# A change to a kernel

A Trainium2 kernel in Tile for eight cores. Each change is traced through the code before it is run; then its result is given, and at the end why.

## The reference

~~~python
import jax, jax.numpy as jnp
from jax import lax
import numpy as np
D_MODEL = 1024
BATCH = 1
SEQ = 1024
DEPTH = 2
N_A = DEPTH // 2
N_B = DEPTH - N_A
CHUNK = 64
LEFT_CHUNKS = 8
BAND = (LEFT_CHUNKS + 1) * CHUNK
PAD = LEFT_CHUNKS * CHUNK
D_RNN = D_MODEL
LRU_BLOCKS = 8
LRU_BW = D_RNN // LRU_BLOCKS
CONV_W = 4
LRU_C = 8.0
N_HEADS = 16
HEAD_DIM = D_MODEL // N_HEADS
MAX_REL = 2 * CHUNK
MIN_REL = -(CHUNK - 1)
NREL = MAX_REL - MIN_REL + 1
D_FF = 4 * D_MODEL
EPS = 1e-6
kernel_name = 'yoco_rglru_chunk_relbias_hybrid'
def rmsnorm(x, g):
    xf = x.astype(jnp.float32)
    y = xf * lax.rsqrt(jnp.mean(xf * xf, axis=-1, keepdims=True) + EPS)
    return (y * g.astype(jnp.float32)).astype(x.dtype)
def causal_depthwise_conv(x, w, b):
    s = x.shape[1]
    xp = jnp.pad(x, ((0, 0), (CONV_W - 1, 0), (0, 0)))
    out = b + xp[:, 0:s] * w[0]
    for k in range(1, CONV_W):
        out = out + xp[:, k:k + s] * w[k]
    return out
def rg_lru(x, w_gate, b_gate, lam):
    bsz, s, _ = x.shape
    xf = x.astype(jnp.float32)
    xb = xf.reshape(bsz, s, LRU_BLOCKS, LRU_BW)
    g = jnp.einsum('bsnd,nde->bsne', xb, w_gate.astype(jnp.float32)) + b_gate.astype(jnp.float32)
    r = jax.nn.sigmoid(g[..., :LRU_BW]).reshape(bsz, s, D_RNN)
    i = jax.nn.sigmoid(g[..., LRU_BW:]).reshape(bsz, s, D_RNN)
    log_a = -LRU_C * r * jax.nn.softplus(-lam.astype(jnp.float32))
    a = jnp.exp(log_a)
    b = jnp.sqrt(-jnp.expm1(2.0 * log_a)) * (i * xf)
    def combine(left, right):
        a1, b1 = left
        a2, b2 = right
        return a1 * a2, a2 * b1 + b2
    _, h = lax.associative_scan(combine, (a, b), axis=1)
    return h.astype(x.dtype)
def recurrent_block(x, w_in, conv_w, conv_b, w_gate, b_gate, lam, w_out):
    u = x @ w_in
    gate, rec = u[..., :D_RNN], u[..., D_RNN:]
    rec = causal_depthwise_conv(rec, conv_w, conv_b)
    h = rg_lru(rec, w_gate, b_gate, lam)
    return (jax.nn.gelu(gate) * h) @ w_out
def shared_kv(x, kv_norm, w_kv, k_norm):
    bsz, s, _ = x.shape
    h = rmsnorm(x, kv_norm)
    kv = (h @ w_kv).reshape(bsz, s, 2, N_HEADS, HEAD_DIM)
    k = rmsnorm(kv[:, :, 0], k_norm)
    v = kv[:, :, 1]
    k = jnp.pad(k.transpose(0, 2, 1, 3), ((0, 0), (0, 0), (PAD, 0), (0, 0)))
    v = jnp.pad(v.transpose(0, 2, 1, 3), ((0, 0), (0, 0), (PAD, 0), (0, 0)))
    return k, v
def chunk_band_attention(q, k_pad, v_pad, rel_bias):
    bsz, s = q.shape[:2]
    nc = s // CHUNK
    qc = q.reshape(bsz, nc, CHUNK, N_HEADS, HEAD_DIM).transpose(1, 0, 3, 2, 4)
    qi = jnp.arange(CHUNK)[:, None]
    kj = jnp.arange(BAND)[None, :]
    dist = qi + PAD - kj
    idx = jnp.clip(dist, MIN_REL, MAX_REL) - MIN_REL
    bias = rel_bias.astype(jnp.float32)[:, idx]
    scale = HEAD_DIM ** -0.5
    def one_chunk(args):
        c, qb = args
        kb = lax.dynamic_slice_in_dim(k_pad, c * CHUNK, BAND, axis=2)
        vb = lax.dynamic_slice_in_dim(v_pad, c * CHUNK, BAND, axis=2)
        sc = jnp.einsum('bhqd,bhkd->bhqk', qb, kb).astype(jnp.float32) * scale + bias
        valid = (c * CHUNK - PAD + jnp.arange(BAND)) >= 0
        sc = jnp.where(valid, sc, -jnp.inf)
        p = jax.nn.softmax(sc, axis=-1).astype(vb.dtype)
        return jnp.einsum('bhqk,bhkd->bhqd', p, vb)
    o = lax.map(one_chunk, (jnp.arange(nc), qc))
    return o.transpose(1, 0, 3, 2, 4).reshape(bsz, s, N_HEADS * HEAD_DIM)
def sqrelu_mlp(x, w_up, w_down):
    return jnp.square(jax.nn.relu(x @ w_up)) @ w_down
def setup_float32(seed: int = 0) -> dict:
    key = jax.random.key(0)
    ks = jax.random.split(key, 24)
    f32 = jnp.float32
    def nrm(k, shape, fan_in):
        return jax.random.normal(k, shape, f32) * (fan_in ** -0.5)
    def gain(k, shape):
        return 1.0 + 0.05 * jax.random.normal(k, shape, f32)
    x = jax.random.normal(ks[0], (BATCH, SEQ, D_MODEL), f32)
    a_norm = gain(ks[1], (N_A, D_MODEL))
    a_w_in = nrm(ks[2], (N_A, D_MODEL, 2 * D_RNN), D_MODEL)
    a_conv_w = nrm(ks[3], (N_A, CONV_W, D_RNN), CONV_W)
    a_conv_b = 0.01 * jax.random.normal(ks[4], (N_A, D_RNN), f32)
    a_w_gate = nrm(ks[5], (N_A, LRU_BLOCKS, LRU_BW, 2 * LRU_BW), LRU_BW)
    a_b_gate = 0.01 * jax.random.normal(ks[6], (N_A, LRU_BLOCKS, 2 * LRU_BW), f32)
    u = jax.random.uniform(ks[7], (N_A, D_RNN), f32, 0.9, 0.999)
    base = u ** (1.0 / LRU_C)
    a_lambda = jnp.log(base) - jnp.log1p(-base)
    a_w_out = nrm(ks[8], (N_A, D_RNN, D_MODEL), D_RNN)
    kv_norm = gain(ks[9], (D_MODEL,))
    w_kv = nrm(ks[10], (D_MODEL, 2 * N_HEADS * HEAD_DIM), D_MODEL)
    k_norm = gain(ks[11], (HEAD_DIM,))
    b_norm = gain(ks[12], (N_B, D_MODEL))
    b_w_q = nrm(ks[13], (N_B, D_MODEL, N_HEADS * HEAD_DIM), D_MODEL)
    b_q_norm = gain(ks[14], (N_B, HEAD_DIM))
    b_rel_bias = 0.1 * jax.random.normal(ks[15], (N_B, N_HEADS, NREL), f32)
    b_w_o = nrm(ks[16], (N_B, N_HEADS * HEAD_DIM, D_MODEL), N_HEADS * HEAD_DIM)
    mlp_norm = gain(ks[17], (DEPTH, D_MODEL))
    w_up = nrm(ks[18], (DEPTH, D_MODEL, D_FF), D_MODEL)
    w_down = nrm(ks[19], (DEPTH, D_FF, D_MODEL), D_FF)
    return {'x': x, 'a_norm': a_norm, 'a_w_in': a_w_in, 'a_conv_w': a_conv_w,
            'a_conv_b': a_conv_b, 'a_w_gate': a_w_gate, 'a_b_gate': a_b_gate,
            'a_lambda': a_lambda, 'a_w_out': a_w_out, 'kv_norm': kv_norm, 'w_kv': w_kv,
            'k_norm': k_norm, 'b_norm': b_norm, 'b_w_q': b_w_q, 'b_q_norm': b_q_norm,
            'b_rel_bias': b_rel_bias, 'b_w_o': b_w_o, 'mlp_norm': mlp_norm,
            'w_up': w_up, 'w_down': w_down}
def reference_float32(x, a_norm, a_w_in, a_conv_w, a_conv_b, a_w_gate, a_b_gate, a_lambda,
              a_w_out, kv_norm, w_kv, k_norm, b_norm, b_w_q, b_q_norm, b_rel_bias,
              b_w_o, mlp_norm, w_up, w_down):
    bsz, s, _ = x.shape
    h = x
    k_pad = None
    v_pad = None
    for l in range(DEPTH):
        if l < N_A:
            h = h + recurrent_block(rmsnorm(h, a_norm[l]), a_w_in[l], a_conv_w[l], a_conv_b[l],
                                    a_w_gate[l], a_b_gate[l], a_lambda[l], a_w_out[l])
        else:
            if l == N_A:
                k_pad, v_pad = shared_kv(h, kv_norm, w_kv, k_norm)
            j = l - N_A
            q = (rmsnorm(h, b_norm[j]) @ b_w_q[j]).reshape(bsz, s, N_HEADS, HEAD_DIM)
            q = rmsnorm(q, b_q_norm[j])
            o = chunk_band_attention(q, k_pad, v_pad, b_rel_bias[j])
            h = h + o @ b_w_o[j]
        h = h + sqrelu_mlp(rmsnorm(h, mlp_norm[l]), w_up[l], w_down[l])
    return h
_drawn_inputs = setup_float32
def setup_float32(seed=0):
    import zlib
    import numpy as np
    out = dict(_drawn_inputs(seed))
    spreads = {}
    factors = {'a_b_gate': 8.0,
     'kv_norm': 5.237,
     'k_norm': 8.0,
     'b_norm': 8.0,
     'b_q_norm': 8.0,
     'b_rel_bias': 8.0}
    for name, (base, spread) in spreads.items():
        noise = np.random.default_rng([zlib.crc32(name.encode()), seed]).standard_normal(out[name].shape)
        drawn = base * np.exp(spread * noise) if base else spread * noise
        out[name] = __import__('jax').numpy.asarray(drawn.astype(out[name].dtype))
    for name, factor in factors.items():
        out[name] = (out[name] * factor).astype(out[name].dtype)
    return out
def setup_inputs():
    return {k: jnp.asarray(v).astype(jnp.bfloat16) for k, v in setup_float32(0).items()}
def reference(**inputs):
    out = reference_float32(**{k: v.astype(jnp.float32) for k, v in inputs.items()})
    return jax.tree.map(lambda v: v.astype(jnp.bfloat16), out)
~~~

## The kernel

This version passes the check below. Parts that the changes do not touch are left out, as marked.

~~~python
import numpy as np
# ... lines 2 to 7 stand in the diff
ACTF = mybir.ActivationFunctionType
ALU = mybir.AluOpType
AX = mybir.AxisListType
ET = mybir.EngineType
ALL = ("core_a", "core_b", "hbm")
# ... lines 13 to 24 stand in the diff
        "a_conv_b": (None, ALL),
        "a_w_gate": (None, ALL, None, None),
        "a_b_gate": (None, ALL, None),
        "a_lambda": (None, ALL),
        "b_rel_bias": (None, ALL, None),
        "w_up": (None, None, "hbm"),
        "w_down": (None, "hbm", None),
    }
def kernel(tc: tile.TileContext, ins: dict, outs: list) -> None:
    nc = tc.nc
    out = outs[0]
    V, S, G, T, Y = nc.vector, nc.scalar, nc.gpsimd, nc.tensor, nc.sync
# ... lines 37 to 46 left out
    ):
        def mm1(name="mm1", dt=F32, n=512):
            return ps.tile([128, n], dt, name=name, tag="mm1")
        def mm2(name="mm2"):
            return pb.tile([128, 1024], F32, name=name, tag="mm2")
        ghT = act.tile([128, 8, 128], F16, name="ghT")
        xAB0 = act.tile([128, 2, NK, 128], F16, name="xAB0")
        xAB1 = act.tile([128, 2, NK, 128], F16, name="xAB1")
        prt0 = act.tile([128, 2, 512], F16, name="prt0")
        prt1 = act.tile([128, 2, 512], F16, name="prt1")
        k_all = act.tile([128, 8, 128], F16, name="k_all")
# ... lines 58 to 65 stand in the diff
        pa = pa_cm.__enter__()
        win = pa.tile([128, 2, NK, 128], BF16, name="win")
        w_in = ins["a_w_in"][0].rearrange("(k p) (h n) -> p h k n", p=128, h=2)
        prowA = cst.tile([8, 128], BF16, name="prowA")
        prowC = cst.tile([8, 128], BF16, name="prowC")
        prow2 = cst.tile([34, 128], BF16, name="prow2")
        eye = cst.tile([128, 128], F16, name="eye")
        wg = pa.tile([128, 256], BF16, name="wg")
        rb = cst.tile([2, 192], BF16, name="rb")
# ... lines 75 to 85 left out
        G.dma_start(out=eye[:], in_=eye_d[:, :])
        G.dma_start(out=prowA[:], in_=rows_of("a_norm"))
        spid = S.partition_id()
        S.dma_start(out=win[:, 1, :, :], in_=w_in[:, 1, :, bass.ds(spid * 128, 128)])
        row = 0
        for name in ("a_conv_w", "a_conv_b", "a_b_gate", "a_lambda"):
            v = rows_of(name)
            G.dma_start(out=prowC[row:row + v.shape[0], :], in_=v)
            row += v.shape[0]
        G.dma_start(out=wg[:], in_=ins["a_w_gate"][0, 0])
        pid = Y.partition_id()
        Y.dma_start(out=win[:, 0, :, :], in_=w_in[:, 0, :, bass.ds(pid * 128, 128)])
        Y.dma_start_transpose(out=xTo[:], in_=ins["x"][0, bass.ds(pid * 128, 128), :])
        with tc.collective(
# ... lines 100 to 109 stand in the diff
                cc.wait_inc(sem, inc, acquire=[dst])
            def to_peer(dst, src):
                sem = next(sems)
                for arm in tc.SwitchCoreId([ET.Pool], n=128):
# ... lines 114 to 132 stand in the diff
                G.dma_start(out=prow2[row:row + v.shape[0], :], in_=v)
                row += v.shape[0]
            for v in (ins["k_norm"].rearrange("(o p) -> o p", o=1), ins["b_q_norm"][:, :]):
                for h in range(2):
                    G.dma_start(out=prow2[row:row + 1, 64 * h:64 * h + 64], in_=v)
                row += 1
            G.dma_start(out=rb[:], in_=ins["b_rel_bias"][0])
            epsc = cst.tile([128, 4], F32, name="epsc")
# ... lines 141 to 157 stand in the diff
            rsb = pa.tile([128, D], F32, name="rsb")
            cv = pa.tile([128, D], F16, name="cv")
            tr = pa.tile([128, D], F32, name="tr")
            ti = pa.tile([128, D], F32, name="ti")
            aa = pa.tile([128, D], F32, name="aa")
            th = pa.tile([128, D], F32, name="th")
            a2 = pa.tile([128, D], F32, name="a2")
            hh = pa.tile([128, D], F32, name="hh")
            gl = pa.tile([128, D], F32, name="gl")
            gh = pa.tile([128, D], F16, name="gh")
            halves = [slice(0, 512), slice(512, 1024)]
# ... lines 169 to 190 left out
            def row_rstd(h):
                sl = halves[h]
# ... lines 193 to 213 left out
            def gate_act(h, pg):
                sl = halves[h]
# ... lines 216 to 219 left out
            def decay(h):
                sl = halves[h]
                V.tensor_tensor(out=a2[:, sl], in0=aa[:, sl], in1=aa[:, sl], op=ALU.mult)
                V.scalar_tensor_tensor(out=th[:, sl], in0=a2[:, sl], scalar=1.0, in1=th[:, sl], op0=ALU.add, op1=ALU.mult)
            def drive(h):
                sl = halves[h]
                V.scalar_tensor_tensor(out=ti[:, sl], in0=ti[:, sl], scalar=1.0, in1=cv[:, sl], op0=ALU.add, op1=ALU.mult)
            g0 = gram(0)
            win_scale(1)
            gram_diag(0, g0)
            pp = mm1("ppC")
            T.matmul(pp[:, 0:8], lhsT=prowC[:], rhs=eye[0:8, 0:8], start=True, stop=True)
# ... lines 232 to 237 stand in the diff
            for k in range(4):
                V.tensor_scalar(out=cdg[:, k, :], in0=eye[:], scalar1=cw[:, k:k + 1], scalar2=None, op0=ALU.mult)
            hbg = cst.tile([128, 2], F32, name="hbg")
            V.tensor_scalar(out=hbg[:], in0=bg, scalar1=0.5, scalar2=None, op0=ALU.mult)
            g1 = gram(1)
            rec_evac(0, r0)
# ... lines 244 to 267 stand in the diff
            gate_act(0, pg0)
            proj_in(r1, 1, 1, range(4, NK))
            rec_evac(1, r1)
            conv(1)
            gp0 = mm1("gate0")
            proj_in(gp0, 0, 0, range(NK))
            pg1 = gates(1)
            gate_act(1, pg1)
            gp1 = mm1("gate1")
            proj_in(gp1, 1, 0, range(NK))
            decay(0)
# ... lines 279 to 302 stand in the diff
            pc2 = cst.tile([128, 34], F32, name="pc2")
            V.tensor_copy(out=pc2[:], in_=pp[:, 0:34])
            mn, kvn, bn, gkq = pc2[:, 0:16], pc2[:, 16:24], pc2[:, 24:32], pc2[:, 32:34]
            pa_cm.__exit__(None, None, None)
            late_cm = tc.sbuf_pool(name="late", bufs=1, reuse_waits="tile")
            late = late_cm.__enter__()
            rfar = cst.tile([2, 1], F32, name="rfar")
            V.tensor_copy(out=rfar[:], in_=rb[:, 191:192])
            V.tensor_scalar(out=rx[:, 0:192], in0=rb[:], scalar1=rfar[:], scalar2=None, op0=ALU.subtract)
            G.dma_start(out=bias_scratch[:, :], in_=rx[:])
            brev = cst.tile([128, 192], F16, name="brev")
            for h in range(2):
# ... lines 315 to 329 stand in the diff
                return sq
            def meansq_row(sq):
                p = mm1("ms")
                for k in range(NK):
                    T.matmul(p[:, 0:128], lhsT=onesD[:], rhs=sq[:, k, :], start=(k == 0), stop=(k == NK - 1))
                return p
            def meansq_col(sq):
                p = mm1("msc")
                for k in range(NK):
                    T.matmul(p[:, 0:1], lhsT=sq[:, k, :], rhs=onesD[:, 0:1], start=(k == 0), stop=(k == NK - 1))
                return p
            def mlp_scale(p, n):
                s = late.tile([128, 128], F32, name="msc", tag="msc")
# ... lines 343 to 352 stand in the diff
                        V.tensor_tensor(out=o, in0=r[:].rearrange("p (f r t) -> p f r t", f=f, r=2),
                                        in1=p[:].rearrange("p (f r t) -> p f r t", f=f, r=2), op=ALU.mult)
# ... lines 355 to 365 stand in the diff
                    for f2 in range(2):
                        p = mm1("up")
                        for f in range(2):
                            ff = 2 * f2 + f
                            for k in range(NK):
                                T.matmul(p[:, 256 * f:256 * f + 256], lhsT=up[j][:, k, 128 * ff:128 * ff + 128],
                                         rhs=xAB[:, :, k, :], start=(k == 0), stop=(k == NK - 1), skip_group_check=True)
                        sq(hid[:, :, 4 * j + 2 * f2:4 * j + 2 * f2 + 2, :].rearrange("p r f t -> p f r t"), p, 2)
            def own_x(xAB):
                return xAB[:, 0].rearrange("p k t -> p (k t)")
            def peer_x(xAB):
                return xAB[:, 1].rearrange("p k t -> p (k t)")
            h1 = late.tile([128, NK, 128], F16, name="h1", tag="h13")
            out_proj(w_out, ghT, xTo, h1, xAB0, mn)
            to_peer(peer_x(xAB0), own_x(xAB0))
            hid = late.tile([128, 2, 16, 128], F16, name="hid", tag="hid")
            sqh = squares(h1, "h1")
# ... lines 383 to 446 stand in the diff
            V.tensor_copy(out=gk[:, 1:2], in_=gkq[:, 1:2])
            ks = late.tile([128, 8, 128], F16, name="ks")
            qs = late.tile([128, 8, 128], F16, name="qs")
# ... lines 450 to 479 stand in the diff
            G.memset(qbd[:], 0.0)
            qv = q_all[:].rearrange("p s (c t) -> p (s c) t", c=2)
            for g in range(4):
                V.tensor_copy(out=qbd[0:64, 4 * g:4 * g + 4, 0:64], in_=qv[0:64, 4 * g:4 * g + 4, :])
                V.tensor_copy(out=qbd[64:128, 4 * g:4 * g + 4, 64:128], in_=qv[64:128, 4 * g:4 * g + 4, :])
            kf = k_all[:].rearrange("p s t -> p (s t)")
            oT = late.tile([128, 16, 64], F16, name="oT")
# ... lines 487 to 492 left out
            def scores(c):
                bs, nb, lo, hi = spans[c]
                sp = mm2("sp")
                b0 = max(hi - 192, lo)
                for (x0, x1) in ((lo, min(hi, 512)), (512, hi)):
# ... lines 498 to 502 left out
                    if y0 < x1:
                        T.matmul(sp[:, y0:x1], lhsT=eye[:], rhs=bias[:, 192 - (hi - y0):192 - (hi - x1)],
                                 start=False, stop=True)
                nm = wk.tile([128, 1], F32, name="nm", tag="nm", bufs=4)
                V.tensor_reduce(out=nm[:], in_=sp[:, lo:hi], axis=AX.X, op=ALU.max, negate=True)
                P = wk.tile([128, 640], F16, name="P", tag="P", bufs=4)
                w = nb * 128
                if lo > 0:
                    G.memset(P[:, 0:lo], 0.0)
# ... lines 512 to 518 stand in the diff
                P, sm = Ps[c]
                V.reciprocal(out=sm[:], in_=sm[:])
                V.tensor_scalar(out=P[:, lo:hi], in0=P[:, lo:hi], scalar1=sm[:], scalar2=None, op0=ALU.mult)
            def transposes(c):
                bs, nb, lo, hi = spans[c]
                P, _ = Ps[c]
                pt = mm1("pt", F16, 1024)
# ... lines 526 to 530 left out
            def weighted(c):
                bs, nb, lo, hi = spans[c]
# ... lines 533 to 538 left out
                if c % 4 == 3:
                    ov = op[:].rearrange("p (c t) -> p c t", c=4)
                    V.tensor_copy(out=oT[0:64, c - 3:c + 1, :], in_=ov[0:64, :, 0:64])
                    V.tensor_copy(out=oT[64:128, c - 3:c + 1, :], in_=ov[64:128, :, 64:128])
            for i in range(19):
                if i < 16:
                    scores(i)
                if 1 <= i <= 16:
                    normalise(i - 1)
                if 2 <= i <= 17:
# ... lines 549 to 554 stand in the diff
            to_peer(peer_x(xAB1), own_x(xAB1))
            hid = late.tile([128, 2, 16, 128], F16, name="hid", tag="hid")
            sq3 = squares(h3, "h3")
            res = late.tile([128, D], F16, name="res")
            def stats1():
                st["c"] = mlp_scale(meansq_col(sq3), 1)
                pr = mm2("res")
                for k in range(NK):
# ... lines 563 to 587 stand in the diff
~~~

## The check

Each version is built for the chip and then run in the instruction-level simulator with its race detector on. The run must end, and the outputs must be finite and agree with the reference within bounds. A version can fail by a data race, a semaphore race, a deadlock, NaN or inf, wrong values, a read of memory that it has not written, or a refusal by the build. The simulator fills memory that was never written with NaN and refuses most reads of bytes that still belong to an earlier tile. Tile gives a tile its slot at its first write; tiles of one tag take their slots in the order in which the code first writes them, while other ready work may be reordered; a deadlock over slots is found when the kernel is built.

## Change 1, to the kernel above

~~~diff
--- before.py
+++ after.py
@@ -2,6 +2,8 @@
 import concourse.bass as bass
 import concourse.tile as tile
 from concourse import mybir
+from concourse.kernels.custom_comms.operand import get_peer_info
+from concourse.libnrt import ArmIdentity
 F32 = mybir.dt.float32
 F16 = mybir.dt.float16
 BF16 = mybir.dt.bfloat16
@@ -13,12 +15,17 @@
 EPS = 1e-6
 D = 1024
 NK = 8
+PIECES = [(0, 512), (512, 768), (768, 1024)]
+M_GROUPS = [(0, 1), (2, 3), (4, 5), (6,), (7,)]
 HS = 64.0
 GROUPS = [list(range(8))]
 SET_LNEXP = "natural_log_exp_and_others"
 SET_TANH = "exp_and_others"
 SET_SQRT = "sqrt_and_others"
 SET_GELU = "gelu_apprx_tanh_and_others"
+PHYS = {ArmIdentity(k, n=128).logical: ArmIdentity(k, n=128).pa for k in range(128)}
+def peer_mask(src, dst):
+    return get_peer_info(src, dst).peer_dma_mask
 def input_shard_spec():
     return {
         "a_conv_w": (None, None, ALL),
@@ -58,8 +65,10 @@
         q_all = act.tile([128, 8, 128], F16, name="q_all")
         v_all = act.tile([128, 8, 128], F16, name="v_all")
         o_all = act.tile([128, 8, 128], F16, name="o_all")
-        outg = act.tile([128, 2, 8, 512], BF16, name="outg")
-        shared = [ghT, xAB0, xAB1, prt0, prt1, k_all, q_all, v_all, o_all, outg]
+        outg = [act.tile([128, 7, c1 - c0], BF16, name="outg%d" % i) for i, (c0, c1) in enumerate(PIECES)]
+        shared = [ghT, xAB0, xAB1, prt0, prt1, k_all, q_all, v_all, o_all] + outg
+        for t in outg:
+            G.memset(t[:], 0.0)
         xT = wp.tile([128, NK, 512], BF16, name="xT0", tag="w"), wp.tile([128, NK, 512], BF16, name="xT1", tag="w")
         xTo = act.tile([128, NK, 128], BF16, name="xTo")
         pa_cm = tc.sbuf_pool(name="pa", bufs=1)
@@ -100,10 +109,20 @@
             replica_groups=GROUPS, sems=16, shared_outs=[t[:] for t in shared]
         ) as cc:
             sems = iter(cc.sems)
-            def gather(dst, src):
+            def to_rank0(dst, src):
                 sem = next(sems)
-                inc = cc.remote_dma_broadcast_einops(dst, src, remote_sem=sem, repeat="R p f -> S p R f")
-                cc.wait_inc(sem, inc, acquire=[dst])
+                for arm in tc.SwitchCoreId([ET.Pool], n=128):
+                    rank = arm.logical % 8
+                    root = PHYS[arm.logical - rank]
+                    if rank:
+                        mask = peer_mask(arm.pa, root)
+                        cc.remote_dma(dst[:, rank - 1, :], src, remote_sem=sem, pid=root.pnc, routing_id=root.rid,
+                                      dma_engine_mask=mask)
+                    else:
+                        inc = 0
+                        for r in range(1, 8):
+                            inc += bin(peer_mask(PHYS[arm.logical + r], root)).count("1")
+                        cc.wait_inc(sem, inc, acquire=[dst[:]])
             def all2all(dst, src):
                 sem = next(sems)
                 inc = cc.remote_dma_broadcast_einops(dst, src, remote_sem=sem, rearrange="R p S f -> S p R f")
@@ -114,19 +133,30 @@
                     cc.remote_dma(dst, src, remote_sem=sem, pid=arm.pa.pnc ^ 1, routing_id=arm.pa.rid,
                                   dma_engine_mask=0xFFFF)
                 cc.wait_inc(sem, 16, acquire=[dst])
-            def chunk(name, ap):
+            stream = []
+            def after(inst, earlier):
+                tc.add_manual_dep(inst.ins, earlier.ins.name,
+                                  mybir.DependencyInfo(mybir.DependencyClass.Sync, mybir.DependencyReason.DATA),
+                                  reason="weights are loaded between the exchanges")
+            def chunk(name, ap, gate=None):
                 t = wp.tile(list(ap.shape), BF16, name=name, tag="w")
-                Y.dma_start(out=t[:], in_=ap)
+                i = Y.dma_start(out=t[:], in_=ap)
+                if gate is not None:
+                    after(i, gate)
+                if len(stream) >= 2:
+                    after(i, stream[-2])
+                stream.append(i)
                 return t
+            def chunks(name, aps, gate=None):
+                return [chunk("%s%d" % (name, i), a, gate if i == 0 else None) for i, a in enumerate(aps)]
             def rows4(w):
                 r = w.rearrange("(c j p) n -> c p j n", p=128, j=4)
                 return [r[i] for i in range(r.shape[0])]
             def colsw(w, n=512):
                 r = w.rearrange("(k p) n -> p k n", p=128)
                 return [r[:, :, n * i:n * i + n] for i in range(w.shape[1] // n)]
-            w_out = [chunk("wo_a%d" % i, a) for i, a in enumerate(rows4(ins["a_w_out"][0]))]
-            up0 = [chunk("up0_%d" % i, a) for i, a in enumerate(colsw(ins["w_up"][0]))]
-            dn0 = [chunk("dn0_%d" % i, a) for i, a in enumerate(rows4(ins["w_down"][0]))]
+            w_out = chunks("wo_a", rows4(ins["a_w_out"][0]))
+            up0 = chunks("up0_", colsw(ins["w_up"][0]))
             row = 0
             for name in ("mlp_norm", "kv_norm", "b_norm"):
                 v = rows_of(name)
@@ -141,17 +171,17 @@
             V.memset(epsc[:, 0:1], EPS)
             V.memset(epsc[:, 1:2], EPS / HS)
             ones = cst.tile([128, 128], F16, name="ones")
-            G.memset(ones[:], 1.0)
+            V.memset(ones[:], 1.0)
             onesD = cst.tile([128, 128], BF16, name="onesD")
-            G.memset(onesD[:], 1.0 / D)
+            V.memset(onesD[:], 1.0 / D)
             bones = cst.tile([128, 128], BF16, name="bones")
-            G.memset(bones[:], 0.0)
-            G.memset(bones[0:64, 0:64], 1.0)
-            G.memset(bones[64:128, 64:128], 1.0)
+            V.memset(bones[:], 0.0)
+            V.memset(bones[0:64, 0:64], 1.0)
+            V.memset(bones[64:128, 64:128], 1.0)
             rx = cst.tile([2, 256], F16, name="rx")
-            G.memset(rx[:], 0.0)
+            V.memset(rx[:], 0.0)
             recp = pa.tile([128, 3 + D], F16, name="recp")
-            G.memset(recp[:, 0:3], 0.0)
+            V.memset(recp[:, 0:3], 0.0)
             winS = pa.tile([128, 2, NK, 128], F16, name="winS")
             cdg = pa.tile([128, 4, 128], BF16, name="cdg")
             gm = pa.tile([128, D], F16, name="gm")
@@ -232,6 +262,22 @@
             pc = cst.tile([128, 8], F32, name="pc")
             V.tensor_copy(out=pc[:], in_=pp[:, 0:8])
             cw, cb, bg, lam = pc[:, 0:4], pc[:, 4:5], pc[:, 5:7], pc[:, 7:8]
+            lt = cst.tile([128, 8], F32, name="lt")
+            S.activation(out=lt[:, 0:1], in_=lam, func=ACTF.Abs)
+            S.activation(out=lt[:, 1:2], in_=lt[:, 0:1], func=ACTF.Exp, scale=-1.0)
+            V.tensor_scalar(out=lt[:, 2:3], in0=lt[:, 1:2], scalar1=1.0, scalar2=None, op0=ALU.add)
+            S.activation(out=lt[:, 3:4], in_=lt[:, 2:3], func=ACTF.Ln)
+            V.tensor_scalar(out=lt[:, 3:4], in0=lt[:, 3:4], scalar1=1e-30, scalar2=None, op0=ALU.add)
+            V.tensor_scalar(out=lt[:, 2:3], in0=lt[:, 2:3], scalar1=-1.0, scalar2=1e-30, op0=ALU.add, op1=ALU.add)
+            V.reciprocal(out=lt[:, 2:3], in_=lt[:, 2:3])
+            V.tensor_tensor(out=lt[:, 3:4], in0=lt[:, 3:4], in1=lt[:, 2:3], op=ALU.mult)
+            V.tensor_tensor(out=lt[:, 3:4], in0=lt[:, 3:4], in1=lt[:, 1:2], op=ALU.mult)
+            V.tensor_scalar(out=lt[:, 4:5], in0=lam, scalar1=-1.0, scalar2=0.0, op0=ALU.mult, op1=ALU.max)
+            V.tensor_tensor(out=lt[:, 4:5], in0=lt[:, 4:5], in1=lt[:, 3:4], op=ALU.add)
+            k4 = cst.tile([128, 1], F32, name="k4")
+            nk4 = cst.tile([128, 1], F32, name="nk4")
+            V.tensor_scalar(out=k4[:], in0=lt[:, 4:5], scalar1=4.0, scalar2=None, op0=ALU.mult)
+            V.tensor_scalar(out=nk4[:], in0=lt[:, 4:5], scalar1=-4.0, scalar2=None, op0=ALU.mult)
             r0 = mm1("rec0")
             proj_in(r0, 0, 1, range(NK))
             row_rstd(0)
@@ -244,24 +290,8 @@
             gram_diag(1, g1)
             conv(0)
             row_rstd(1)
-            lt = cst.tile([128, 8], F32, name="lt")
-            S.activation(out=lt[:, 0:1], in_=lam, func=ACTF.Abs)
-            S.activation(out=lt[:, 1:2], in_=lt[:, 0:1], func=ACTF.Exp, scale=-1.0)
-            V.tensor_scalar(out=lt[:, 2:3], in0=lt[:, 1:2], scalar1=1.0, scalar2=None, op0=ALU.add)
-            S.activation(out=lt[:, 3:4], in_=lt[:, 2:3], func=ACTF.Ln)
             S.preload_act_table_set(SET_TANH)
             win_scale(0)
-            V.tensor_scalar(out=lt[:, 3:4], in0=lt[:, 3:4], scalar1=1e-30, scalar2=None, op0=ALU.add)
-            V.tensor_scalar(out=lt[:, 2:3], in0=lt[:, 2:3], scalar1=-1.0, scalar2=1e-30, op0=ALU.add, op1=ALU.add)
-            V.reciprocal(out=lt[:, 2:3], in_=lt[:, 2:3])
-            V.tensor_tensor(out=lt[:, 3:4], in0=lt[:, 3:4], in1=lt[:, 2:3], op=ALU.mult)
-            V.tensor_tensor(out=lt[:, 3:4], in0=lt[:, 3:4], in1=lt[:, 1:2], op=ALU.mult)
-            V.tensor_scalar(out=lt[:, 4:5], in0=lam, scalar1=-1.0, scalar2=0.0, op0=ALU.mult, op1=ALU.max)
-            V.tensor_tensor(out=lt[:, 4:5], in0=lt[:, 4:5], in1=lt[:, 3:4], op=ALU.add)
-            k4 = cst.tile([128, 1], F32, name="k4")
-            nk4 = cst.tile([128, 1], F32, name="nk4")
-            V.tensor_scalar(out=k4[:], in0=lt[:, 4:5], scalar1=4.0, scalar2=None, op0=ALU.mult)
-            V.tensor_scalar(out=nk4[:], in0=lt[:, 4:5], scalar1=-4.0, scalar2=None, op0=ALU.mult)
             r1 = mm1("rec1")
             proj_in(r1, 1, 1, range(0, 4))
             pg0 = gates(0)
@@ -279,24 +309,28 @@
             drive(0)
             V.tensor_tensor(out=gl[:, halves[0]], in0=gp0[:], in1=rsb[:, halves[0]], op=ALU.mult)
             S.preload_act_table_set(SET_SQRT)
-            S.activation(out=th[:, halves[0]], in_=th[:, halves[0]], func=ACTF.Sqrt)
+            S.activation(out=th[:, halves[0]], in_=th[:, halves[0]], func=ACTF.Sqrt, scale=0.25)
             decay(1)
-            S.activation(out=th[:, halves[1]], in_=th[:, halves[1]], func=ACTF.Sqrt)
+            S.activation(out=th[:, halves[1]], in_=th[:, halves[1]], func=ACTF.Sqrt, scale=0.25)
             S.preload_act_table_set(SET_GELU)
             drive(1)
             def scan(h):
                 sl = halves[h]
-                V.tensor_tensor(out=ti[:, sl], in0=th[:, sl], in1=ti[:, sl], op=ALU.mult)
+                (V if h == 0 else G).tensor_tensor(out=ti[:, sl], in0=th[:, sl], in1=ti[:, sl], op=ALU.mult)
                 V.tensor_tensor_scan(out=hh[:, sl], data0=aa[:, sl], data1=ti[:, sl],
                                      initial=0.0 if h == 0 else hh[:, 511:512], op0=ALU.mult, op1=ALU.add)
+            V.tensor_tensor(out=gl[:, halves[1]], in0=gp1[:], in1=rsb[:, halves[1]], op=ALU.mult)
             scan(0)
-            V.tensor_tensor(out=gl[:, halves[1]], in0=gp1[:], in1=rsb[:, halves[1]], op=ALU.mult)
             scan(1)
             for sl in halves:
                 S.activation(out=gl[:, sl], in_=gl[:, sl], func=ACTF.Gelu_apprx_tanh)
-                V.scalar_tensor_tensor(out=gh[:, sl], in0=hh[:, sl], scalar=0.5, in1=gl[:, sl],
-                                       op0=ALU.mult, op1=ALU.mult)
+                (G if sl is halves[0] else V).tensor_tensor(out=gh[:, sl], in0=hh[:, sl], in1=gl[:, sl], op=ALU.mult)
             S.preload_act_table_set(SET_LNEXP)
+            def keep_warm(rhs, n):
+                p = mm1("warm")
+                for _ in range(n):
+                    T.matmul(p[:], lhsT=eye[:], rhs=rhs, start=True, stop=True)
+            keep_warm(cv[:, 0:512], 26)
             all2all(ghT[:], gh[:].rearrange("p (s t) -> p s t", s=8))
             pp = mm1("pp2")
             T.matmul(pp[:, 0:34], lhsT=prow2[:], rhs=eye[0:34, 0:34], start=True, stop=True)
@@ -315,15 +349,28 @@
                 src = bias_scratch[h:h + 1, :]
                 ov = bass.AP(src.tensor, src.offset, [[1, 64], [1, 192]])
                 G.dma_start(out=brev[64 * h:64 * h + 64, :], in_=ov)
+            def k_outer(p, n, ks, lhsT, rhs, w=128, last=True):
+                for i, k in enumerate(ks):
+                    for j in range(n):
+                        T.matmul(p[:, w * j:w * j + w], lhsT=lhsT(j, k), rhs=rhs(k), start=(i == 0 and j == 0),
+                                 stop=(last and i == len(ks) - 1), skip_group_check=True)
             def out_proj(w, src, res, dst, xAB, gain):
-                p = mm2("op")
-                for m in range(NK):
-                    for s in range(8):
-                        T.matmul(p[:, 128 * m:128 * m + 128], lhsT=w[s // 4][:, s % 4, 128 * m:128 * m + 128],
-                                 rhs=src[:, s, :], start=(s == 0), stop=(s == 7), skip_group_check=True)
-                    V.tensor_tensor(out=dst[:, m, :], in0=p[:, 128 * m:128 * m + 128], in1=res[:, m, :], op=ALU.add)
-                    V.tensor_scalar(out=xAB[:, 0, m, :], in0=dst[:, m, :], scalar1=gain[:, m:m + 1], scalar2=None,
-                                    op0=ALU.mult)
+                for ms in M_GROUPS:
+                    p = mm1("op")
+                    for j, m in enumerate(ms):
+                        for s in range(8):
+                            T.matmul(p[:, 128 * j:128 * j + 128], lhsT=w[s // 4][:, s % 4, 128 * m:128 * m + 128],
+                                     rhs=src[:, s, :], start=(s == 0), stop=(s == 7), skip_group_check=True)
+                    n = len(ms)
+                    V.tensor_tensor(out=dst[:, ms[0]:ms[0] + n, :], in0=p[:, 0:128 * n].rearrange("p (m t) -> p m t", m=n),
+                                    in1=res[:, ms[0]:ms[0] + n, :], op=ALU.add)
+                    for m in ms:
+                        gain_mul(m, xAB[:, 0, m, :], dst[:, m, :], gain[:, m:m + 1])
+            def gain_mul(m, o, i_, g):
+                if m % 2 == 0:
+                    S.activation(out=o, in_=i_, func=ACTF.Copy, scale=g)
+                else:
+                    V.tensor_scalar(out=o, in0=i_, scalar1=g, scalar2=None, op0=ALU.mult)
             def squares(hT, name):
                 sq = late.tile([128, NK, 128], BF16, name="sq_" + name, tag="sqh")
                 G.tensor_tensor(out=sq[:], in0=hT[:], in1=hT[:], op=ALU.mult)
@@ -343,10 +390,11 @@
                 S.activation(out=s[:, 0:n], in_=p[:, 0:n], func=ACTF.Ln, scale=1.0 / HS, bias=epsc[:, 1:2])
                 S.activation(out=s[:, 0:n], in_=s[:, 0:n], func=ACTF.Exp, scale=-1.0)
                 return s
-            def mlp_up(xAB, up, hid, after_own):
+            def mlp_up(xAB, up, hid, after_first, after_own):
+                last = [None]
                 def sq(o, p, f=None):
                     r = wk.tile([128, 512], F16, name="relu", tag="relu")
-                    S.activation(out=r[:], in_=p[:], func=ACTF.Relu, scale=1.0 / HS)
+                    last[0] = S.activation(out=r[:], in_=p[:], func=ACTF.Relu, scale=1.0 / HS)
                     if f is None:
                         V.tensor_tensor(out=o, in0=r[:], in1=p[:], op=ALU.mult)
                     else:
@@ -355,11 +403,10 @@
                 for r in range(2):
                     for j in range(2):
                         p = mm1("up")
-                        for f in range(4):
-                            for k in range(NK):
-                                T.matmul(p[:, 128 * f:128 * f + 128], lhsT=up[j][:, k, 128 * f:128 * f + 128],
-                                         rhs=xAB[:, r, k, :], start=(k == 0), stop=(k == NK - 1), skip_group_check=True)
+                        k_outer(p, 4, range(NK), lambda f, k: up[j][:, k, 128 * f:128 * f + 128], lambda k: xAB[:, r, k, :])
                         sq(hid[:, r, 4 * j:4 * j + 4, :].rearrange("p f t -> p (f t)"), p)
+                        if r == 0 and j == 0:
+                            after_first(last[0])
                     if r == 0:
                         after_own()
                 for j in range(2, 4):
@@ -383,64 +430,66 @@
             st = {}
             def stats0():
                 st["s"] = mlp_scale(meansq_row(sqh), 128)
-            mlp_up(xAB0, up0, hid, stats0)
-            wkv = [chunk("wkv%d" % i, a) for i, a in enumerate(colsw(ins["w_kv"]))]
-            wq = [chunk("wq%d" % i, a) for i, a in enumerate(colsw(ins["b_w_q"][0]))]
-            wo = [chunk("wo_b%d" % i, a) for i, a in enumerate(rows4(ins["b_w_o"][0]))]
-            up1 = [chunk("up1_%d" % i, a) for i, a in enumerate(colsw(ins["w_up"][1]))]
-            dn1 = [chunk("dn1_%d" % i, a) for i, a in enumerate(rows4(ins["w_down"][1]))]
+            gates_at = {}
+            mlp_up(xAB0, up0, hid, lambda i: gates_at.update(mlp0=i), stats0)
+            dn0 = chunks("dn0_", rows4(ins["w_down"][0]), gates_at["mlp0"])
+            wkv = chunks("wkv", colsw(ins["w_kv"]))
+            wq = chunks("wq", colsw(ins["b_w_q"][0]))
+            wo = chunks("wo_b", rows4(ins["b_w_o"][0]))
             snd = late.tile([128, 2, 512], F16, name="snd", tag="snd", bufs=2)
-            pB = mm2("dnB")
-            for m in range(NK):
-                for f in range(16):
-                    T.matmul(pB[:, 128 * m:128 * m + 128], lhsT=dn0[f // 4][:, f % 4, 128 * m:128 * m + 128],
-                             rhs=hid[:, 1, f, :], start=(f == 0), stop=(f == 15), skip_group_check=True)
-                if m % 4 == 3:
-                    n = m // 4
-                    S.activation(out=snd[:, n, :], in_=pB[:, 512 * n:512 * n + 512], func=ACTF.Copy)
-                    to_peer(prt0[:, n, :], snd[:, n, :])
+            def dn_w(m, f):
+                return dn0[f // 4][:, f % 4, 128 * m:128 * m + 128]
+            for n in range(2):
+                pB = mm1("dnB")
+                k_outer(pB, 4, range(16), lambda j, f: dn_w(4 * n + j, f), lambda f: hid[:, 1, f, :])
+                S.activation(out=snd[:, n, :], in_=pB[:], func=ACTF.Copy)
+                to_peer(prt0[:, n, :], snd[:, n, :])
             h2 = late.tile([128, NK, 128], F16, name="h2")
             hk = late.tile([128, NK, 128], F16, name="hk")
             hq = late.tile([128, NK, 128], F16, name="hq")
-            pA = mm2("dnA")
             sc = st["s"]
+            for ms in M_GROUPS:
+                n = len(ms)
+                pA = mm1("dnA")
+                for j, m in enumerate(ms):
+                    o = pA[:, 128 * j:128 * j + 128]
+                    for f in range(16):
+                        T.matmul(o, lhsT=dn_w(m, f), rhs=hid[:, 0, f, :], start=(f == 0), stop=False, skip_group_check=True)
+                    T.matmul(o, lhsT=eye[:], rhs=prt0[:, m // 4, 128 * (m % 4):128 * (m % 4) + 128], start=False, stop=True,
+                             skip_group_check=True)
+                t = wk.tile([128, 2, 128], F32, name="mo", tag="mo")
+                V.tensor_tensor(out=t[:, 0:n, :], in0=pA[:, 0:128 * n].rearrange("p (m t) -> p m t", m=n),
+                                in1=sc[:].unsqueeze(1).to_broadcast([128, n, 128]), op=ALU.mult)
+                V.tensor_tensor(out=h2[:, ms[0]:ms[0] + n, :], in0=t[:, 0:n, :], in1=h1[:, ms[0]:ms[0] + n, :], op=ALU.add)
+                for m in ms:
+                    gain_mul(m, hk[:, m, :], h2[:, m, :], kvn[:, m:m + 1])
             for m in range(NK):
-                o = pA[:, 128 * m:128 * m + 128]
-                for f in range(16):
-                    T.matmul(o, lhsT=dn0[f // 4][:, f % 4, 128 * m:128 * m + 128],
-                             rhs=hid[:, 0, f, :], start=(f == 0), stop=False, skip_group_check=True)
-                T.matmul(o, lhsT=eye[:], rhs=prt0[:, m // 4, 128 * (m % 4):128 * (m % 4) + 128], start=False, stop=True,
-                         skip_group_check=True)
-                t = wk.tile([128, 128], F32, name="mo", tag="mo")
-                V.tensor_tensor(out=t[:], in0=o, in1=sc[:], op=ALU.mult)
-                V.tensor_tensor(out=h2[:, m, :], in0=t[:], in1=h1[:, m, :], op=ALU.add)
-                V.tensor_scalar(out=hk[:, m, :], in0=h2[:, m, :], scalar1=kvn[:, m:m + 1], scalar2=None, op0=ALU.mult)
-            for m in range(NK):
-                V.tensor_scalar(out=hq[:, m, :], in0=h2[:, m, :], scalar1=bn[:, m:m + 1], scalar2=None, op0=ALU.mult)
+                gain_mul(m, hq[:, m, :], h2[:, m, :], bn[:, m:m + 1])
             sq2 = squares(h2, "h2")
             def proj_T(hx, w, name, mid):
-                p = mm2(name)
-                for m in range(NK):
-                    for k in range(NK):
-                        T.matmul(p[:, 128 * m:128 * m + 128], lhsT=w[m // 4][:, k, 128 * (m % 4):128 * (m % 4) + 128],
-                                 rhs=hx[:, k, :], start=(k == 0), stop=(k == NK - 1), skip_group_check=True)
-                    mid(m)
-                return p
-            def head_sq(p, name):
-                sq = late.tile([128, 8, 128], BF16, name="sq" + name, tag="sqn")
+                ps_ = []
                 for n in range(2):
-                    S.activation(out=sq[:, 4 * n:4 * n + 4, :].rearrange("p s t -> p (s t)"), in_=p[:, 512 * n:512 * n + 512],
-                                 func=ACTF.Square)
+                    p = mm1(name)
+                    k_outer(p, 4, range(0, 4), lambda j, k: w[n][:, k, 128 * j:128 * j + 128], lambda k: hx[:, k, :], last=False)
+                    mid(n)
+                    for k in range(4, NK):
+                        for j in range(4):
+                            T.matmul(p[:, 128 * j:128 * j + 128], lhsT=w[n][:, k, 128 * j:128 * j + 128], rhs=hx[:, k, :],
+                                     start=False, stop=(k == NK - 1), skip_group_check=True)
+                    ps_.append(p)
+                return ps_
+            def head_sq(p, name, n):
+                sq = late.tile([128, 4, 128], BF16, name="sq" + name, tag="sqn%d" % n)
+                S.activation(out=sq[:].rearrange("p s t -> p (s t)"), in_=p[n][:], func=ACTF.Square)
                 return sq
-            def head_norm(p, sq, dst, gcol, scale, n):
-                pn = mm1("hn")
-                T.matmul(pn[:], lhsT=bones[:], rhs=sq[:, 4 * n:4 * n + 4, :], start=True, stop=False)
-                T.matmul(pn[:], lhsT=bones[:], rhs=ebc[:].unsqueeze(1).to_broadcast([128, 4, 128]), start=False, stop=True)
+            def head_norm(p, sq, dst, gcol, pn, n):
+                T.matmul(pn, lhsT=bones[:], rhs=sq[:], start=True, stop=False)
+                T.matmul(pn, lhsT=bones[:], rhs=ebc[:].unsqueeze(1).to_broadcast([128, 4, 128]), start=False, stop=True)
                 r = wk.tile([128, 512], F32, name="hr", tag="hr", bufs=2)
-                S.activation(out=r[:], in_=pn[:], func=ACTF.Ln)
+                S.activation(out=r[:], in_=pn, func=ACTF.Ln)
                 S.activation(out=r[:], in_=r[:], func=ACTF.Exp, scale=-0.5)
                 V.scalar_tensor_tensor(out=dst[:, 4 * n:4 * n + 4, :].rearrange("p s t -> p (s t)"),
-                                       in0=p[:, 512 * n:512 * n + 512], scalar=gk[:, gcol:gcol + 1], in1=r[:],
+                                       in0=p[n][:], scalar=gk[:, gcol:gcol + 1], in1=r[:],
                                        op0=ALU.mult, op1=ALU.mult)
             gk = cst.tile([128, 2], F32, name="gk")
             V.tensor_scalar(out=gk[:, 0:1], in0=gkq[:, 0:1], scalar1=8.0, scalar2=None, op0=ALU.mult)
@@ -450,30 +499,37 @@
             vs = late.tile([128, 8, 128], F16, name="vs")
             ebc = late.tile([128, 128], BF16, name="ebc")
             rstd = late.tile([128, 1], F32, name="rstd")
-            kp = proj_T(hk, wkv[0:2], "kp", lambda m: None)
-            sqk = head_sq(kp, "k")
-            pm = meansq_row(sq2)
+            kp = proj_T(hk, wkv[0:2], "kp", lambda n: None)
+            sqk = [head_sq(kp, "k", n) for n in range(2)]
+            pm = mm2("ms")
+            for k in range(NK):
+                T.matmul(pm[:, 0:128], lhsT=onesD[:], rhs=sq2[:, k, :], start=(k == 0), stop=(k == NK - 1))
+            for k in range(NK):
+                T.matmul(pm[:, 512:513], lhsT=sq2[:, k, :], rhs=onesD[:, 0:1], start=(k == 0), stop=(k == NK - 1))
             V.tensor_scalar(out=ebc[:], in0=pm[:, 0:128], scalar1=EPS, scalar2=EPS * EPS, op0=ALU.mult, op1=ALU.add)
-            pcl = meansq_col(sq2)
-            S.activation(out=rstd[:], in_=pcl[:, 0:1], func=ACTF.Ln, bias=epsc[:, 0:1])
+            S.activation(out=rstd[:], in_=pm[:, 512:513], func=ACTF.Ln, bias=epsc[:, 0:1])
             S.activation(out=rstd[:], in_=rstd[:], func=ACTF.Exp, scale=-0.5)
-            def k_mid(m):
-                if m in (2, 4):
-                    head_norm(kp, sqk, ks, 0, 8.0, m // 2 - 1)
-                if m == 4:
+            def k_mid(n):
+                pn = mm2("hnk")
+                head_norm(kp, sqk[n], ks, 0, pn[:, 0:512], n)
+                if n == 1:
                     all2all(k_all[:], ks[:])
             qp = proj_T(hq, wq, "qp", k_mid)
-            sqq = head_sq(qp, "q")
+            sqq = [head_sq(qp, "q", n) for n in range(2)]
             for n in range(2):
                 vp = mm1("vp")
                 for k in range(NK):
                     T.matmul(vp[:], lhsT=hk[:, k, :], rhs=wkv[2 + n][:, k, :], start=(k == 0), stop=(k == NK - 1))
-                    if k == 5:
-                        head_norm(qp, sqq, qs, 1, 1.0, n)
+                    if (n, k) in ((0, 4), (1, 0)):
+                        pn = mm2("hnq")
+                        head_norm(qp, sqq[n], qs, 1, pn[:, 0:512], n)
                 V.tensor_scalar(out=vs[:, 4 * n:4 * n + 4, :].rearrange("p s t -> p (s t)"), in0=vp[:], scalar1=rstd[:],
                                 scalar2=None, op0=ALU.mult)
+                if n == 0:
+                    pass
             all2all(q_all[:], qs[:])
             all2all(v_all[:], vs[:])
+            keep_warm(ks[:, 0:4, :], 10)
             bias = cst.tile([128, 192], F16, name="bias")
             V.tensor_copy(out=bias[:], in_=brev[:, ::-1])
             qbd = late.tile([128, 16, 128], F16, name="qbd")
@@ -512,7 +568,9 @@
                 if hi < w:
                     G.memset(P[:, hi:w], 0.0)
                 sm = wk.tile([128, 1], F32, name="sm", tag="sm", bufs=4)
-                S.activation(out=P[:, lo:hi], in_=sp[:, lo:hi], func=ACTF.Exp, bias=nm[:], accum_out=sm[:])
+                e = S.activation(out=P[:, lo:hi], in_=sp[:, lo:hi], func=ACTF.Exp, bias=nm[:], accum_out=sm[:])
+                if c == 0:
+                    gates_at["attn"] = e
                 Ps[c] = (P, sm)
             def normalise(c):
                 bs, nb, lo, hi = spans[c]
@@ -549,6 +607,8 @@
                     transposes(i - 2)
                 if i >= 3:
                     weighted(i - 3)
+            up1 = chunks("up1_", colsw(ins["w_up"][1]), gates_at["attn"])
+            keep_warm(oT[:, 8:16, :], 8)
             all2all(o_all[:], oT[:].rearrange("p (s c) t -> p s (c t)", c=2))
             h3 = late.tile([128, NK, 128], F16, name="h3", tag="h13")
             out_proj(wo, o_all, h2, h3, xAB1, mn[:, 8:16])
@@ -563,25 +623,28 @@
                     T.matmul(pr[:, 128 * k:128 * k + 128], lhsT=h3[:, k, :], rhs=eye[:], start=True, stop=True,
                              skip_group_check=True)
                 S.activation(out=res[:], in_=pr[:], func=ACTF.Copy)
-            mlp_up(xAB1, up1, hid, stats1)
+            mlp_up(xAB1, up1, hid, lambda i: gates_at.update(mlp1=i), stats1)
+            dn1 = chunks("dn1_", rows4(ins["w_down"][1]), gates_at["mlp1"])
             snd = late.tile([128, 2, 512], F16, name="snd", tag="snd", bufs=2)
+            pBs = [mm1("dnB") for n in range(2)]
+            for fs in (range(12), range(12, 16)):
+                for n in range(2):
+                    for f in fs:
+                        T.matmul(pBs[n][:], lhsT=hid[:, 1, f, :], rhs=dn1[f // 4][:, f % 4, 512 * n:512 * n + 512],
+                                 start=(f == 0), stop=(f == 15))
             for n in range(2):
-                p = mm1("dnB")
+                S.activation(out=snd[:, n, :], in_=pBs[n][:], func=ACTF.Copy)
+                to_peer(prt1[:, n, :], snd[:, n, :])
+            fin = late.tile([128, D], BF16, name="fin")
+            for n, (c0, c1) in enumerate(PIECES):
+                p = mm1("dnA")
+                w = c1 - c0
                 for f in range(16):
-                    T.matmul(p[:], lhsT=hid[:, 1, f, :], rhs=dn1[f // 4][:, f % 4, 512 * n:512 * n + 512],
-                             start=(f == 0), stop=(f == 15))
-                S.activation(out=snd[:, n, :], in_=p[:], func=ACTF.Copy)
-                to_peer(prt1[:, n, :], snd[:, n, :])
-            fin = late.tile([128, 2, 512], BF16, name="fin")
-            ov = out[0].rearrange("(r p) (n f) -> p r n f", p=128, n=2)
-            for n in range(2):
-                p = mm1("dnA")
-                for f in range(16):
-                    T.matmul(p[:], lhsT=hid[:, 0, f, :], rhs=dn1[f // 4][:, f % 4, 512 * n:512 * n + 512],
-                             start=(f == 0), stop=False)
-                T.matmul(p[:], lhsT=eye[:], rhs=prt1[:, n, :], start=False, stop=True)
-                V.scalar_tensor_tensor(out=fin[:, n, :], in0=p[:], scalar=st["c"][:, 0:1],
-                                       in1=res[:, 512 * n:512 * n + 512], op0=ALU.mult, op1=ALU.add)
-                gather(outg[:, n, :, :], fin[:, n, :])
-                Y.dma_start(out=ov[:, :, n, :], in_=outg[:, n, :, :])
+                    T.matmul(p[:, 0:w], lhsT=hid[:, 0, f, :], rhs=dn1[f // 4][:, f % 4, c0:c1], start=(f == 0), stop=False)
+                T.matmul(p[:, 0:w], lhsT=eye[:], rhs=prt1[:].rearrange("p n f -> p (n f)")[:, c0:c1], start=False, stop=True)
+                V.scalar_tensor_tensor(out=fin[:, c0:c1], in0=p[:, 0:w], scalar=st["c"][:, 0:1],
+                                       in1=res[:, c0:c1], op0=ALU.mult, op1=ALU.add)
+                to_rank0(outg[n], fin[:, c0:c1])
+                Y.dma_start(out=out[0][0:128, c0:c1], in_=fin[:, c0:c1])
+                Y.dma_start(out=out[0][128:1024, c0:c1].rearrange("(r p) f -> p r f", p=128), in_=outg[n][:])
             late_cm.__exit__(None, None, None)
~~~

### Trace

1. Hunks in order.
- Imports, `PIECES`, `M_GROUPS`, `PHYS`, `peer_mask`: new constants.
- `outg`: one tile becomes three `[128, 7, w]` tiles, zeroed on Pool and listed in `shared`.
- `gather` becomes `to_rank0`, with the wait inside a switch arm.
- `chunk` gains manual dependencies; `dn0`, `up1`, `dn1` load later (tag "w").
- Small memsets move from Pool to Vector.
- The `lt`/`k4` chain moves up; Sqrt takes `scale=0.25`; some products go to Pool; `keep_warm` is added (tag mm1).
- `k_outer`, `out_proj`, `gain_mul`, `mlp_up`, the down projections and `proj_T` are regrouped from mm2 into mm1; head norms and `ms` go to mm2.
- The last stage has three pieces and new stores.

2. Space. `outg` was 2·8·512·2 = 16384 bytes per partition and is now 7·1024·2 = 14336. `fin` stays at 2048. The two `sqn` tags hold 1024 each against one of 2048. `mo` grows by 512 bytes per buffer. On balance these sizes shrink, so no full sum is needed.

3. Semaphores. `sems=16`. Uses: ghT 1, xAB0 1, prt0 2, k/q/v/o 4, xAB1 1, prt1 2, pieces 3, which is 14. The iterator does not run out, and no semaphore is reused.

4. `to_rank0`. For logical core 5: rank 5, root `PHYS[0]`, destination `dst[:, 4, :]`, source `fin[:, c0:c1]`, both `[128, w]`. Rank 7 writes slot 6, the last of seven. On core 0, `inc` sums the popcounts for r = 1..7. Sender and root compute the same `peer_mask(PHYS[k], root)`. Can the wait pass early? The passing `to_peer` pairs mask 0xFFFF with 16, one increment per engine, so the popcount sum needs every engine of every sender. The Trainium skill says each participating engine's increment lands after that engine's data, so the full count means all slots have landed.

5. Could the zeroing memset race with a remote write? The memsets precede `tc.collective(... shared_outs=[t[:] for t in shared])`, and the three tiles are in `shared`, as `ghT` and the others are. The printed code does not show how the entry signal is formed. On the root, `acquire=[dst[:]]` then stands before the Y store in program order. Other ranks skip the wait and store zeros from a written tile, so nothing unwritten is read.

6. Which cores' outputs count? After the change only rank 0 holds the full result: its own rows go to `out[0][0:128]`, and ranks 1..7 fill rows 128..1023 through `(r p)`, 896 = 7·128. Other cores write their own rows at 0:128 and zeros below. If the check compared every core's copy, this would be wrong values. The printed lines do not state it; the output declaration is not among them. The text compares "the outputs", and the name and zero fill address a result taken at rank 0. This stays a risk.

7. Weight stream. `dn0_0` waits for the first Relu of `mlp_up`. That Relu needs `up0[0]` and `xAB0`, which rest on `w_out` and `up0`, queued earlier on Y. `up1_0` waits for the Exp of chunk 0, needing k, q and `bias`; `wkv` and `wq` were queued earlier. `dn1_0` waits for the Relu on `up1[0]`. Each load also waits for the one two places back. Does any gate depend on a load behind it? None does. Slots: tag order is now xT, wo_a, up0, dn0, wkv, wq, wo_b, up1, dn1, which is also consumption order except that v's `wkv[2:4]` are read after `wq`. Those reads need nothing later than `wq`, so no cycle forms even where `wo_b` waits for a slot.

8. `k_outer` flags. For `up`, j=0,k=0 has `start=True` and clears the bank. Then j=1..3 at k=0 have `start=False`. The Trainium skill's PSUM page states that a matmul without the flag overwrites where the bit is clear, and the four column blocks are disjoint. At k=1 all bits are set, so it adds. This is the page's "first matmul issued in that bank only" idiom. `proj_T` stops at k=3 with `last=False`, then runs k=4..7 with `start=False`; `mid` between them writes only an mm2 tile, another bank.

9. `out_proj` and `dnA` keep `start=(s == 0)` per block inside one bank. Block j=0 finishes all its matmuls before j=1 clears the bits, and clearing leaves data. Groups (0,1), (4,5), (7,) cover 256, 256 and 128 columns; the Vector read spans 128·n. `prt0[:, m // 4, ...]` indexes m=7 as half 1, columns 384:512. The broadcast of `sc` is `[128, n, 128]` and matches `t[:, 0:n, :]`.

10. mm1 slots. At the first half of `qp[0]`, kp0, kp1 and qp0 are live. `k_mid(0)` frees kp0, then qp1 is written; `k_mid(1)` frees kp1. Then qp0, qp1, vp0 are live, and `head_norm` at (0,4) frees qp0; vp1 follows with qp1. The peak need is three. The pool count is in omitted lines. The former code needed two live mm2 tiles (`kp`, `qp`), so mm2 has at least two slots, four banks; this bounds mm1 at four and does not prove three. However, `gp0` stayed live while `gp1` was written, and `op` stays live across four chunks beside `pt`. No cycle is visible.

11. mm2 uses: `ms` writes bank one at 0:128 and bank two at column 512, so its two accumulation groups do not share bits. `hnk`, `hnq` are read once by Ln and released. `sqn0` for q is written after k's reader in `k_mid(0)`. No cycle.

12. `keep_warm`. `cv[:, 0:512]` is consumed by the earlier gates, before `pa` exits; `ks[:, 0:4, :]` is written by `head_norm(..., 0)`; `oT[:, 8:16, :]` by chunks 8 to 15. Each is 512 F16 columns into one bank, with `start=True`, and nobody reads the result.

13. Arithmetic. sqrt(0.25·th) = 0.5·sqrt(th), so `ti`, the scan and `hh` carry the 0.5 formerly applied in `gh`; `aa` is unchanged and the initial value is already scaled. Pool's operands `th`, `ti`, `hh`, `gl` are SBUF, legal there. `sl is halves[0]` holds in the loop. The moved `lt` chain reads `lam` after `pc` is written; `k4` precedes `gate_act`.

14. `gain_mul` uses Copy with `scale=g`, a `[128, 1]` F32 column. The Trainium skill's ScalarE page allows scale as a per-partition pointer operand; bias is not given. `mn`, `kvn`, `bn` are in `pc2`, written earlier.

15. Tail. `pBs` are two banks; f runs 0..11 for both, then 12..15, with start at 0 and stop at 15. Piece 1 is columns 512:768 of the flattened `prt1`, whose two halves were both acquired. `fin` is read by both the remote send and the Y store, two reads. Pieces write disjoint columns.

16. Weighing. No certain fault stands. The riskiest new access is the Y read of `outg[n]` on rank 0, closed by `cc.wait_inc(sem, inc, acquire=[dst[:]])` with the full popcount sum. The residual risks are non-root outputs being compared and the arm-local wait. The forecast is that the version passes.

Verdict before the run: it passes the check (chance of passing: 77 in 100).

### Result

The version passed the check.

## Why change 1 passed

A near version produced NaN or inf:

~~~text
concourse.bass_interp.WorkerFailure: Worker process crashed during simulation: 1 (exit code 1), 2 (exit code 1), 3 (exit code 1), 4 (exit code 1), 5 (exit code 1), 6 (exit code 1), 7 (exit code 1), 8 (exit code 1)
Worker 1 raised bass_rust.NonfiniteError: hh_206 has 1020 nan elements, 1.556396484375%
(The other workers' errors are in this exception's `raised`, and on stderr.)
~~~

From that version to this one:

~~~diff
--- before.py
+++ after.py
@@ -331,5 +331,5 @@
                 for _ in range(n):
                     T.matmul(p[:], lhsT=eye[:], rhs=rhs, start=True, stop=True)
-            keep_warm(hh[:, 0:256].bitcast(F16), 16)
+            keep_warm(cv[:, 0:512], 26)
             all2all(ghT[:], gh[:].rearrange("p (s t) -> p s t", s=8))
             pp = mm1("pp2")
~~~

The closest risk is an instruction whose result nobody needs. `keep_warm` runs `T.matmul(p[:], lhsT=eye[:], rhs=rhs, start=True, stop=True)` into a `warm` tile that is never read, but its operand is still read and checked.

The near version passed `hh[:, 0:256].bitcast(F16)`. `hh` is an F32 tile, so 256 columns become 512 F16 columns, each holding half of a float's bits. A low half is arbitrary mantissa bits, and about 1 in 32 has an all-ones F16 exponent, which is NaN or inf. Half of 128 x 512 = 65536 elements are low halves, 32768, so about 1024 such patterns are expected. The message reports 1020 NaN, and 1020 / 65536 is exactly 1.556396484375%. The F32 values in `hh` need not be wrong; the reinterpretation makes the NaN. The message names `hh_206` but no instruction; the bitcast matmul operand is the reader, since its line is the only difference and the passing version still reads the F32 `hh` for `gh` without fault.

The passing line `keep_warm(cv[:, 0:512], 26)` reads `cv`, declared F16, in its own type; `drive(0)` uses the same half as data. The call stands before `pa_cm.__exit__`, so the tile is still held. The count 26 instead of 16 does not bear on it. The deciding rule, that a non-finite operand stops the run even if its product is unused, comes from the message and the one-line difference.

On a chip. No chip run of this version is shown, and a pass in the simulator leaves that open.

The trace in hindsight. The forecast was right. Step 12 came nearest: it named who consumes `cv` and noted 512 F16 columns into one bank, but did not ask whether the values are finite in that type; "nobody reads the result" is true and protects nothing.

Step 5 is false in "Other ranks skip the wait": `cc.wait_inc` holds nothing itself, and the join pads the other arms, so the Y store of `outg[n]` after the join waits for the largest total on every rank. Step 7's "Each load also waits" is false for the first two, since the test is `len(stream) >= 2`. Step 1 is false where it moves `mlp_up` and all the down projections from mm2 to mm1: `mlp_up` and the last layer's `dnB` and `dnA` already used mm1.

The pass settles step 6's doubt about the other cores' outputs in the simulator, and step 10's slots at the build. Steps 10 and 12 rested partly on left-out lines.

To carry over. When a change adds dummy matmuls to keep TensorE busy, check that the operand holds finite values in the dtype it is read as; a bitcast of F32 data to F16 can yield NaN, which stops the run even if the product is discarded.
